# A change to a kernel

A Trainium2 kernel in raw Bass. Each change is traced through the code before it is run; then its result is given, and at the end why.

## The inputs

From the reference program:

~~~python
D_MODEL = 1024
BATCH = 1
SEQ = 512
DEPTH = 2
N_MIXERS = 2
SB_HEADS = 16
SB_HEAD_DIM = D_MODEL // SB_HEADS
SB_BLOCK = 128
RET_HEADS = 4
RET_QK_DIM = D_MODEL // RET_HEADS
RET_V_DIM = 2 * D_MODEL // RET_HEADS
RET_CHUNK = 128
ROPE_BASE = 10000.0
MLP_HIDDEN = 4 * D_MODEL
RMS_EPS = 1e-6
GN_EPS = 1e-6
N_SB_LAYERS = (DEPTH + N_MIXERS - 1) // N_MIXERS
N_RET_LAYERS = DEPTH // N_MIXERS
F32 = jnp.float32
DEPTH_2 = 1
CHUNK = 64
EPS = 1e-6
ATT_HEADS = 8
ATT_KV_HEADS = 2
ATT_HEAD_DIM = 64
IDX_HEADS = 8
IDX_HEAD_DIM = 64
TOPK_MAX = 256
Q_BLOCK = 128
MLSTM_HEADS = 4
MLSTM_QK_DIM = 64
MLSTM_V_DIM = 128
CONV_WIDTH = 4
MIX_A = ATT_HEADS * ATT_HEAD_DIM
MIX_B = MLSTM_HEADS * MLSTM_V_DIM
D_FF = 2816
D_IN = sum(SPLIT_WIDTHS)
_drawn_inputs = setup_inputs
def setup_inputs(seed=0):
    out = dict(first_inputs(seed))
    for name, value in second_inputs(seed + 1).items():
        if name != "x":
            out[name + "_2"] = value
    return out
def setup_inputs(seed=0):
    import zlib
    import numpy as np
    out = dict(_drawn_inputs(seed))
    spreads = {}
    factors = {'ffn1_norm_2': 5.055,
     'mix_norm_2': 3.714,
     'q_norm_2': 27.159,
     'k_norm_2': 27.619,
     'idx_k_norm_2': 26.335,
     'conv_b_2': 5.229,
     'b_i_2': 200.0,
     'b_f_2': 39.256,
     'm_head_norm_2': 47.407,
     'ffn2_norm_2': 21.759}
    for name, (base, spread) in spreads.items():
        noise = np.random.default_rng([zlib.crc32(name.encode()), seed]).standard_normal(out[name].shape)
        drawn = base * np.exp(spread * noise) if base else spread * noise
        out[name] = __import__('jax').numpy.asarray(drawn.astype(out[name].dtype))
    for name, factor in factors.items():
        out[name] = (out[name] * factor).astype(out[name].dtype)
    return out
~~~

## The kernel

This version passes the check below. Parts that the changes do not touch are left out, as marked.

~~~python
from contextlib import ExitStack
import numpy as np
import concourse.bass as bass
from concourse import mybir
F32 = mybir.dt.float32
F32R = mybir.dt.float32r
ALU = mybir.AluOpType
ACT = mybir.ActivationFunctionType
AX_X = mybir.AxisListType.X
SBUF_BYTES = 224 * 1024 - 32
ARENA_BYTES = 124032
P = 128
T = 512
TB = T // P
D = 1024
DC = D // P
KC = 8
EPS = 1e-6
# ... lines 19 to 24 left out
RET_HEADS, RET_QK, RET_V = 4, 256, 512
# ... lines 26 to 39 left out
MIX_STREAM = {"G": 0, "MX": 1, "MV": 5, "MO": 9, "K": 13, "Q": 15, "V": 19, "IK": 20, "IQ": 21, "GATE": 25}
# ... lines 41 to 46 left out
RET_QKV, RET_G = 8, 4
RUN_AT, N_RUN = {}, 0
# ... lines 49 to 57 left out
def slot_of(name, c=0):
    return MIX_ORDER.index((name, c))
# ... lines 60 to 75 left out
NEG_AT = [0, P, 3 * P, 6 * P]
NORMS = [("g_mix0", None), ("g_mlp0", RUN_AT["sb_out"]), ("g_mix1", RUN_AT["ret"] - DC),
# ... lines 78 to 83 stand in the diff
    return N_FINAL * DC + 2 * c + k - N_FINAL if k in (N_FINAL, N_FFN1) else k * DC + c
AHEAD_BANK = 2
# ... lines 86 to 106 left out
def pairs(eng, first, blocks, body, step=2, peel=False):
# ... lines 108 to 119 left out
def build(nc, stream, params, tables, tables_ret, tables_mix, x_in, out):
    with ExitStack() as ctx:
        where = [(nc.sbuf_base + 63) // 64 * 64]
        def sb(name, shape, dt=F32, over=None):
            size = int(np.prod(shape[1:])) * 4
            spot = where[0] if over is None else over
            t = nc.alloc_sbuf_tensor_at(name, shape, dt, offset=spot)
            if over is None:
                where[0] += (size + 31) // 32 * 32
            return t
        def sem(name):
            return ctx.enter_context(nc.semaphore(name))
        x_hi = sb("x_hi", [P, DC, T], F32R)
        x_lo = sb("x_lo", [P, DC, T], F32R)
        w_hi = sb("w_hi", [P, 2, KC, P], F32R)
        w_lo = sb("w_lo", [P, 2, KC, P], F32R)
        arena = where[0]
        top = arena + ARENA_BYTES
        where[0] = top
        h = sb("h", [P, DC, T])
        raw = sb("raw", [P, 2, KC, P])
# ... lines 141 to 157 stand in the diff
            c = PARAMS[name][0] + i
            return prm[0:rows, c:c + 1]
        where[0] = arena
        u_hi = sb("u_hi", [P, 2, KC, T], F32R)
        u_lo = sb("u_lo", [P, 2, KC, T], F32R)
        u_act = sb("u_act", [P, T])
        u = sb("u", [P, 2, T])
        sq_new = sb("sq_new", [P, T])
        std_final = sb("std_final", [P, T])
        inv_final = sb("inv_final", [P, T])
        where[0] = arena
        x_tok = sb("x_tok", [P, TB, D])
        where[0] = arena
# ... lines 171 to 187 left out
        where[0] = arena
        y_hi = sb("y_hi", [P, 2 * DC, T], F32R)
        y_lo = sb("y_lo", [P, 2 * DC, T], F32R)
        tab_ret = sb("tab_ret", [P, 2 + RET_HEADS, T])
# ... lines 192 to 210 left out
        r_sum, r_rstd = xn[:, 0], xn[:, 1]
        v_mean = sb("v_mean", [P, 2, TB])
        where[0] = arena
# ... lines 214 to 232 left out
        where[0] = mg_at
# ... lines 234 to 242 left out
        tab_mix = sb("tab_mix", [P, 6, P])
# ... lines 244 to 267 left out
        ps = ctx.enter_context(nc.psum_tensor("ps", [P, 8, T], F32))
# ... lines 269 to 286 left out
        def sig(name):
            if name not in made:
                made[name] = sem(name)
            return made[name]
        block = ctx.enter_context(nc.Block())
        @block.sync
        def _(sp):
            def load_x(i):
                cols = slice(i * D // 4, (i + 1) * D // 4)
                sp.dma_start(x_tok[:, :, cols], x_in.rearrange("(b p) d -> p b d", p=P)[:, :, cols]).then_inc(sig(f"x_in_{i}"), 16)
            def load(n):
                sp.wait_ge(lo_done, number(n, 1))
# ... lines 299 to 301 left out
            def load_as(n, block):
                sp.wait_ge(lo_done, n + 1)
                sp.dma_start(raw[:, n % 2], stream[block].rearrange("p (k m) -> p k m", m=P)).then_inc(raw_full[n % 2], 16)
# ... lines 305 to 307 left out
            def load_keys_and_gates(n):
                sp.wait_ge(lo_done, n + 1)
                index, gate = RUN_AT["mix"] + MIX_STREAM["IK"], RUN_AT["mix"] + MIX_STREAM["G"]
                part(n, 0, index, 0, IDX_DIM).then_inc(sig("parts_in"), 16)
                part(n, 64, gate, 32, 56).then_inc(sig("parts_in"), 16)
                part(n, GATE_IW, gate, 0, IDX_HEADS).then_inc(raw_full[n % 2], 16)
            def load_both_keys(n):
                sp.wait_ge(lo_done, n + 1)
# ... lines 316 to 318 left out
            def load_halves(n, block, half):
                sp.wait_ge(lo_done, n + 1)
                cols = slice(half * KC // 2 * P, (half + 1) * KC // 2 * P)
                sp.dma_start(raw[:, n % 2].rearrange("p (a k) m -> p a (k m)", a=2),
# ... lines 323 to 326 left out
            def load_run(first, last):
# ... lines 328 to 330 left out
                pairs(sp, first, (last - first) // 2 * 2, load_two)
                if (last - first) % 2:
                    load(last - 1)
            sp.dma_start(tab[:, 0], tables[:, 0]).then_inc(sig("ident_in"), 16)
            load_x(0)
            sp.dma_start(prm[:, 0:DC], params[:, 0:DC]).then_inc(sig("gain_in"), 16)
# ... lines 337 to 341 left out
            sp.dma_start(tab[:, 1:4], tables[:, 1:4]).then_inc(sig("tables_in"), 16)
# ... lines 343 to 352 stand in the diff
                    load_keys_and_gates(RUN_AT["mix"] + s)
                elif name == "KK":
# ... lines 355 to 360 left out
            for i in range(2):
                sp.wait_ge(stored[i], 16 * DC // 2)
        @block.scalar
        def _(act):
            def split_hi(n):
# ... lines 366 to 373 left out
                nc.scalar.activation(w_hi[:, slot(n)], raw[:, slot(n)], ACT.Copy).then_inc(hi_done, 1)
# ... lines 375 to 379 left out
            def chunk(k, c):
# ... lines 381 to 385 left out
                if k == N_FFN1:
                    nc.scalar.activation(x_hi[:, c], h[:, c], ACT.Copy, scale=g_both[:, c:c + 1]).then_inc(sig("xh_done"), 1)
                    for norm, gain in ((N_FINAL, 1.0), (N_FFN1, col("g_final", c))):
                        if c >= 1:
                            act.wait_ge(sig("sum_done"), square_at(norm, c - 1) + 1)
                        nc.scalar.activation(xn[:, norm - N_FINAL], h[:, c], ACT.Square, scale=gain).then_inc(sig("sq_done"), 1)
                    return
                nc.scalar.activation(x_hi[:, c], h[:, c], ACT.Copy, scale=col(name, c)).then_inc(sig("xh_done"), 1)
# ... lines 394 to 399 stand in the diff
                    nc.scalar.activation(std_final[:], ps[:, 4], ACT.Sqrt, bias=eps[:, 0:1]).then_inc(sig("std_done"), 1)
# ... lines 401 to 410 left out
            act.wait_ge(sig("consts"), 6)
            act.wait_ge(sig("tables_in"), 32)
# ... lines 413 to 416 left out
            def q_split(p):
                act.wait_ge(bank_free[slot(3 * p)], turn(3 * p, 2))
                nc.scalar.activation(q_hi[:, p % 2], sb_q[:], ACT.Copy).then_inc(sig("qh_done"), 1)
            def k_split(p):
                act.wait_ge(bank_free[slot(3 * p + 1)], turn(3 * p + 1, 2))
                nc.scalar.activation(k_hi[:, p % 2], sb_k[:], ACT.Copy).then_inc(sig("kh_done"), 1)
# ... lines 423 to 430 left out
            def sb_sp_hi(hd):
                act.wait_ge(sig("su_done"), 2 * (hd + 1))
                nc.scalar.activation(sp_hi[:, hd % 2], z_sp[:, hd % 2], ACT.Copy).then_inc(sig("sph_done"), 1)
# ... lines 434 to 436 left out
            def sb_o_hi(p):
                act.wait_ge(sig("av_done"), p + 1)
                nc.scalar.activation(o_hi[:, p], ps[:, o_bank(p)], ACT.Copy).then_inc(sig("oh_done"), 1)
# ... lines 440 to 464 left out
            def ahead_of_norm(first, k):
                for c in range(DC - 1):
                    split_hi(first + c + 2)
# ... lines 468 to 473 stand in the diff
                nc.scalar.activation(flat(u_hi[:, group % 2, at(t, scale, plus)]), u[:, plus],
                                     ACT.Copy).then_inc(sig("uh_done"), 1)
            def mlp(first, chunks_before, norm, next_norm):
                def up(n, t, group, before):
                    for i in range(2):
                        split_hi(later(n, i + 2))
                        if t is None and i == 0 and group == 0:
                            root(norm)
# ... lines 482 to 487 left out
            def ffn(first, chunks_before, norm, next_norm):
                def up(n, t, group, before):
                    split_hi(later(n, 2))
                    if t is None and group == 0:
                        root(norm)
                        if norm == N_FFN1:
# ... lines 494 to 519 left out
            def count(t, scale, plus):
                return plus if t is None else t * scale + plus
# ... lines 522 to 526 left out
            def r_value_high(t, i):
                act.wait_ge(sig("vcen_done"), count(t, 4, 4 * i + 4))
                for b in range(0, TB, 2):
                    nc.scalar.activation(rv_hi[:, b:b + 2], r_v[:, b:b + 2], ACT.Copy).then_inc(sig("rvh_done"), 1)
            def r_weight_high(t, i):
                act.wait_ge(sig("rp_done"), count(t, 4, 4 * i + 4))
                nc.scalar.activation(rp_hi, r_p[:], ACT.Copy).then_inc(sig("rph_done"), 1)
            def r_query_high(t, i):
                act.wait_ge(sig("rot_done"), count(t, 2, 2 * i + 1))
                nc.scalar.activation(rq_hi, r_q[:], ACT.Copy).then_inc(sig("rqkh_done"), 1)
            def r_key_high(t, i):
                act.wait_ge(sig("rot_done"), count(t, 2, 2 * i + 2))
                nc.scalar.activation(rk_hi, r_k[:], ACT.Copy).then_inc(sig("rqkh_done"), 1)
            def r_square(t, i):
# ... lines 541 to 546 stand in the diff
            def r_silu(n, e):
                freed(n)
                nc.scalar.activation(r_g[:, e], r_g[:, e], ACT.Silu).then_inc(sig("rgate_done"), 1)
            def r_high(t, i):
                for e in range(4):
                    act.wait_ge(sig("ry_done"), count(t, 4, 4 * i + e + 1))
                    nc.scalar.activation(flat(y_hi[:, at(t, 4, 4 * i + e)]), r_o[:, e],
                                         ACT.Copy).then_inc(sig("yh_done"), 1)
            def r_head(n, t):
                for m in range(12):
# ... lines 557 to 561 left out
                        r_weight_high(t, 0)
                    if m == 3:
# ... lines 564 to 573 stand in the diff
            def r_last(first):
                i = RET_HEADS - 1
                for m in range(RET_G + DC):
# ... lines 577 to 581 left out
                        r_weight_high(None, i)
                    if m < RET_G:
# ... lines 584 to 590 stand in the diff
            for j in range(RET_QKV):
                split_hi(RUN_AT["ret"] + j + 2)
                if j == 0:
                    root(N_MIX1)
# ... lines 595 to 599 left out
            r_last(RUN_AT["ret_out"] - RET_G)
            ahead_of_norm(RUN_AT["ret_out"] + DC, N_MLP1)
            act.wait_ge(sig("gain_done"), 1)
            mlp(RUN_AT["mlp1"], HIDDEN // P, N_MLP1, N_FFN1)
            ffn(RUN_AT["ffn1"], 2 * HIDDEN // P, N_FFN1, N_MIX)
            n0 = RUN_AT["mix"]
            def idx_square():
                nc.scalar.activation(n_sq[:], ikg[:], ACT.Square).then_inc(sig("hsq_done"), 1)
            def key_square():
                freed(n0 + slot_of("KK"))
                act.wait_ge(sig("hms_done"), 1)
                nc.scalar.activation(n_sq[:], xn[:, 0], ACT.Square).then_inc(sig("hsq_done"), 1)
            def key_twice():
                act.wait_ge(sig("hn_done"), 4)
                nc.scalar.activation(k_n[ATT_DIM:P, 0], k_n[0:ATT_DIM, 0], ACT.Copy).then_inc(sig("kd_done"), 1)
                nc.scalar.activation(k_n[0:ATT_DIM, 1], k_n[ATT_DIM:P, 1], ACT.Copy).then_inc(sig("kd_done"), 1)
# ... lines 616 to 630 left out
            def gate_high():
                act.wait_ge(sig("grow_done"), 5)
                nc.scalar.activation(g_rows[0:ML_HEADS], g_max[:], ACT.Copy).then_inc(sig("ghi_done"), 1)
            def gate_columns():
                act.wait_ge(sig("ma_in"), 1)
                rows = ps[:, 5, 0:2 * TB * ML_HEADS].rearrange("p (a b f) -> p a b f", a=2, b=TB)
                nc.scalar.activation(m_a[:, 0], rows[:, 0], ACT.Copy).then_inc(sig("ma_done"), 1)
# ... lines 638 to 643 left out
            def values_moved(c):
                act.wait_ge(sig("vt_mix"), 1 + c)
                nc.scalar.activation(m_v[:, c, :, 0:ML_V], ps[:, 5].rearrange("p (b f) -> p b f", b=TB),
                                     ACT.Copy).then_inc(sig("vt_moved"), 1)
# ... lines 648 to 650 left out
            def head_qk(h):
                act.wait_ge(sig("mqk_done"), h + 1)
                low, high = slice(0, ML_QK), slice(ML_QK, P)
                for rows in (low, high):
                    nc.scalar.activation(m_qk[rows, 0], ps[low, 0], ACT.Copy, scale=ML_QK ** -0.5).then_inc(sig("mq_moved"), 1)
                    nc.scalar.activation(m_qk[rows, 1], ps[high, 0], ACT.Copy).then_inc(sig("mq_moved"), 1)
# ... lines 657 to 676 left out
            def out_high(h):
                act.wait_ge(sig("my_done"), h + 1)
                nc.scalar.activation(yb_hi[:, h], m_y[:], ACT.Copy).then_inc(sig("yb_hi_done"), 1)
# ... lines 680 to 688 left out
            def query_copy():
                act.wait_ge(sig("qms_done"), 1)
                act.wait_ge(sig("hn_done"), 4)
                nc.scalar.activation(q_ms, ps[:, 1], ACT.Copy).then_inc(sig("qmc_done"), 1)
# ... lines 693 to 697 left out
            def att_values():
                act.wait_ge(sig("vt_mix"), 5)
                nc.scalar.activation(a_v[:].rearrange("p b f -> p (b f)"), ps[:, 5], ACT.Copy).then_inc(sig("vt_moved"), 1)
# ... lines 701 to 708 left out
            def att_turned(u):
# ... lines 710 to 715 left out
                nc.scalar.activation(p_t[:, u % 2, :, 0:seen], ps[:, 2:4, 0:seen], ACT.Copy).then_inc(sig("pt_done"), 1)
            def att_high(tb):
                act.wait_ge(sig("apv_done"), 4 * (tb + 1))
                nc.scalar.activation(ya_hi[:, :, tb * P:(tb + 1) * P], ps[:, 4 + tb % 2].rearrange("p (c f) -> p c f", c=4),
                                     ACT.Copy).then_inc(sig("ya_hi_done"), 1)
# ... lines 721 to 726 left out
            for s in range(MIX_SLOTS + DC):
# ... lines 728 to 789 left out
                if s >= MIX_SLOTS + 4:
                    for m in (2 * (s - MIX_SLOTS - 4), 2 * (s - MIX_SLOTS - 4) + 1):
                        act.wait_ge(sig("mg_done"), m + 1)
                        nc.scalar.activation(mg_hi[:, m], gates[:, 2 * m], ACT.Copy).then_inc(sig("mg_hi_done"), 1)
            ahead_of_norm(RUN_AT["w_out"], N_FFN2)
            def out_chunk(c):
# ... lines 796 to 798 left out
                nc.scalar.activation(out_tok[:, c % 2], ps[:, c % 2], ACT.Copy).then_inc(sig("out_ready"), 1)
# ... lines 800 to 802 left out
            ffn(RUN_AT["ffn2"], 2 * HIDDEN // P + D_FF // P, N_FFN2, None)
        @block.vector
        def _(dve):
# ... lines 806 to 809 left out
            def split_lo(n):
# ... lines 811 to 813 left out
                nc.vector.tensor_tensor(w_lo[:, slot(n)], raw[:, slot(n)], w_hi[:, slot(n)].bitcast(F32),
                                        ALU.subtract).then_inc(lo_done, 1)
# ... lines 816 to 818 left out
            def count(t, scale, plus):
                return plus if t is None else t * scale + plus
            def scaled(n, dst, scale=1.0, op=ALU.mult):
# ... lines 822 to 827 stand in the diff
                nc.vector.scalar_tensor_tensor(out=x_lo[:, c], in0=h[:, c], scalar=gain,
                                               in1=x_hi[:, c].bitcast(F32), op0=ALU.mult,
                                               op1=ALU.subtract).then_inc(sig("xl_done"), 1)
# ... lines 831 to 852 left out
            dve.wait_ge(sig("tables_in"), 32)
            dve.wait_ge(sig("consts"), 6)
# ... lines 855 to 857 left out
            def q_split(p):
                dve.wait_ge(sig("qh_done"), p + 1)
                nc.vector.tensor_tensor(q_lo[:, p % 2], sb_q[:], q_hi[:, p % 2].bitcast(F32),
                                        ALU.subtract).then_inc(sig("ql_done"), 1)
            def k_split(p):
                dve.wait_ge(sig("kh_done"), p + 1)
                nc.vector.tensor_tensor(k_lo[:, p % 2], sb_k[:], k_hi[:, p % 2].bitcast(F32),
                                        ALU.subtract).then_inc(sig("kl_done"), 1)
# ... lines 866 to 870 left out
            def sb_later(hd):
                sp = z_sp[:, hd % 2]
                dve.wait_ge(sig("sp_done"), hd + 1)
                nc.vector.tensor_tensor(sp[:, SUM_0A:SUM_0B].rearrange("p (a f) -> p a f", a=2),
                                        sp[:, S_AT[2]:S_AT[2] + 2 * P].rearrange("p (a f) -> p a f", a=2),
                                        sp[:, S_AT[1] + P:S_AT[1] + 5 * P].rearrange("p (a f) -> p a f", a=2)[:, :, 0:P],
                                        ALU.add).then_inc(sig("su_done"), 1)
                dve.wait_ge(sig("su_done"), 2 * hd + 1)
                nc.vector.tensor_tensor(sp[:, SUM_0B:SP_COLS], sp[:, S_AT[1] + 2 * P:S_AT[1] + 3 * P], sp[:, SUM_1:SUM_0B],
                                        ALU.add).then_inc(sig("su_done"), 1)
            def sb_sp_lo(hd):
                i = hd % 2
                dve.wait_ge(sig("sph_done"), hd + 1)
                nc.vector.tensor_tensor(sp_lo[:, i], z_sp[:, i], sp_hi[:, i].bitcast(F32),
                                        ALU.subtract).then_inc(sig("spl_done"), 1)
            def sb_o_lo(p):
                dve.wait_ge(sig("oh_done"), p + 1)
                nc.vector.tensor_tensor(o_lo[:, p], ps[:, o_bank(p)], o_hi[:, p].bitcast(F32),
                                        ALU.subtract).then_inc(sig("ol_done"), 1)
# ... lines 890 to 895 left out
            nc.vector.tensor_copy(tab_r[:], tab[:, 0:3]).then_inc(sig("tabr_done"), 1)
# ... lines 897 to 902 stand in the diff
                split_lo(n + 1)
# ... lines 904 to 936 left out
            def residual_of_norm(first, k, scale=1.0):
# ... lines 938 to 940 left out
                    low(k, c)
# ... lines 942 to 947 stand in the diff
                                                   op0=ALU.mult, op1=ALU.mult).then_inc(sig("final_done"), 1)
# ... lines 949 to 951 left out
            residual_of_norm(RUN_AT["sb_out"], N_MLP0)
            def hidden_lo(t, scale, plus, done, group):
                dve.wait_ge(sig("uh_done"), done)
                nc.vector.tensor_tensor(flat(u_lo[:, group % 2, at(t, scale, plus)]), u[:, plus],
                                        flat(u_hi[:, group % 2, at(t, scale, plus)]).bitcast(F32),
                                        ALU.subtract).then_inc(sig("ul_done"), 1)
            def mlp(first, chunks_before, norm, next_norm):
                def up(n, t, group, before):
                    for i in range(2):
                        if t is None and i == 0 and group == 0:
                            split_lo(later(n, 2))
                            inverse(norm)
# ... lines 964 to 1049 left out
            def r_decay(t, i):
                dve.wait_ge(sig("rs_done"), count(t, 1, i + 1))
                for kb in range(TB):
                    nc.vector.tensor_tensor(r_p[:, S_AT[kb]:S_AT[kb] + seen_by(kb)], s_flat[:, S_AT[kb]:S_AT[kb] + seen_by(kb)],
                                            flat(tab_ret[:, at(t, 1, 2 + i), 0:seen_by(kb)]), ALU.mult).then_inc(sig("rp_done"), 1)
            def r_value_low(t, i):
                for b in range(0, TB, 2):
                    dve.wait_ge(sig("rvh_done"), count(t, 2, 2 * i + b // 2 + 1))
                    nc.vector.tensor_tensor(rv_lo[:, b:b + 2], r_v[:, b:b + 2], rv_hi[:, b:b + 2].bitcast(F32),
                                            ALU.subtract).then_inc(sig("rvl_done"), 1)
            def r_weight_low(t, i):
                dve.wait_ge(sig("rph_done"), count(t, 1, i + 1))
                nc.vector.tensor_tensor(rp_lo[:], r_p[:], rp_hi.bitcast(F32), ALU.subtract).then_inc(sig("rpl_done"), 1)
            def r_query_low(t, i):
                dve.wait_ge(sig("rqkh_done"), count(t, 2, 2 * i + 1))
                nc.vector.tensor_tensor(rq_lo[:], r_q[:], rq_hi.bitcast(F32), ALU.subtract).then_inc(sig("rqkl_done"), 1)
            def r_key_low(t, i):
                dve.wait_ge(sig("rqkh_done"), count(t, 2, 2 * i + 2))
                nc.vector.tensor_tensor(rk_lo[:], r_k[:], rk_hi.bitcast(F32), ALU.subtract).then_inc(sig("rqkl_done"), 1)
            def r_squares(t, i):
                for e in range(1, 4):
                    dve.wait_ge(sig("rsq_done"), count(t, 4, 4 * i + e + 1))
# ... lines 1072 to 1077 stand in the diff
            def r_normed(t, i):
                step("rrstd_done", count(t, 1, i + 1))
# ... lines 1080 to 1086 left out
            def r_low(t, i):
                for e in range(4):
                    dve.wait_ge(sig("yh_done"), count(t, 4, 4 * i + e + 1))
                    nc.vector.tensor_tensor(flat(y_lo[:, at(t, 4, 4 * i + e)]), r_o[:, e],
                                            flat(y_hi[:, at(t, 4, 4 * i + e)]).bitcast(F32), ALU.subtract).then_inc(sig("yl_done"), 1)
            def r_head(n, t):
# ... lines 1093 to 1098 left out
                rotate(n, r_q, t, 2, between=decayed, ahead=lambda: r_weight_low(t, 0))
                rotate(later(n, 2), r_k, t, 3)
                for j in range(4):
                    r_value(later(n, 4 + j), t, 1, j)
                    split_lo(later(n, 6 + j))
                    if j == 0:
                        r_squares(t, 0)
# ... lines 1106 to 1111 stand in the diff
                r_inverse(t, 0)
                for e in range(4):
# ... lines 1114 to 1122 left out
            def r_last(first):
                i = RET_HEADS - 1
                for e in range(RET_G):
# ... lines 1126 to 1133 left out
                for c in range(DC):
                    n = first + RET_G + c
                    nc.vector.tensor_tensor(h[:, c], product(n), h[:, c], ALU.add).then_inc(bank_free[slot(n)], 1)
# ... lines 1137 to 1152 stand in the diff
            for j in range(4):
                r_value(first + 4 + j, None, 0, j)
# ... lines 1155 to 1162 left out
            r_last(RUN_AT["ret_out"] - RET_G)
            residual_of_norm(RUN_AT["ret_out"] + DC, N_MLP1)
# ... lines 1165 to 1167 left out
            mlp(RUN_AT["mlp1"], HIDDEN // P, N_MLP1, N_FFN1)
            ffn(RUN_AT["ffn1"], 2 * HIDDEN // P, N_FFN1, N_MIX)
            n0 = RUN_AT["mix"]
# ... lines 1171 to 1177 stand in the diff
                                      tab_mix_r[0:ML_HEADS, 0:ML_HEADS].bitcast(F32)).then_inc(sig("tabm_done"), 1)
                nc.vector.tensor_copy(ident_m[:], ident).then_inc(sig("tabm_done"), 1)
# ... lines 1180 to 1189 left out
            def gate_scan():
                total, first = g_sum[0:ML_HEADS], g_li[0:ML_HEADS]
                dve.wait_ge(sig("gexp_done"), 2)
                nc.vector.scalar_tensor_tensor(out=g_lf[:], in0=g_lf[:], scalar=0.0, in1=total, op0=ALU.min,
                                               op1=ALU.subtract).then_inc(sig("grow_done"), 1)
# ... lines 1195 to 1198 left out
                nc.vector.tensor_tensor(g_a[:], first, total, ALU.subtract).then_inc(sig("grow_done"), 1)
# ... lines 1200 to 1203 left out
            def gate_low():
                dve.wait_ge(sig("ghi_done"), 1)
                nc.vector.tensor_tensor(g_rows[32:32 + ML_HEADS], g_max[:], g_rows[0:ML_HEADS].bitcast(F32),
                                        ALU.subtract).then_inc(sig("glo_done"), 1)
# ... lines 1208 to 1339 left out
            def att_low(tb):
                dve.wait_ge(sig("ya_hi_done"), tb + 1)
                part = slice(tb * P, (tb + 1) * P)
                nc.vector.tensor_tensor(ya_lo[:, :, part], ps[:, 4 + tb % 2].rearrange("p (c f) -> p c f", c=4),
                                        ya_hi[:, :, part].bitcast(F32), ALU.subtract).then_inc(sig("ya_lo_done"), 1)
# ... lines 1345 to 1364 left out
            def merged_low(m):
                dve.wait_ge(sig("mg_hi_done"), m + 1)
                nc.vector.tensor_tensor(mg_lo[:, m], gates[:, 2 * m], mg_hi[:, m].bitcast(F32), ALU.subtract).then_inc(
# ... lines 1368 to 1421 left out
        def _(pool):
            for t, value in ((mean_d, 1 / D), (mean_v, 1 / RET_V), (one, 1.0), (neg_one, -1.0), (eps[:, 0:1], EPS), (eps[:, 1:2], EPS * EPS)):
                nc.gpsimd.memset(t, value).then_inc(sig("consts"), 1)
# ... lines 1425 to 1432 left out
            def head_low(h):
                pool.wait_ge(sig("yb_hi_done"), h + 1)
                nc.gpsimd.tensor_tensor(yb_lo[:, h], m_y[:], yb_hi[:, h].bitcast(F32), ALU.subtract).then_inc(sig("yb_lo_done"), 1)
            def add_square(k, c):
                total, square = (sq_sum, xn[:, c % 2]) if k not in (N_FINAL, N_FFN1) else (
                    (sq_sum, sq_new)[k - N_FINAL], xn[:, k - N_FINAL])
                pool.wait_ge(sig("sq_done"), square_at(k, c) + 1)
                if c == 0:
                    nc.gpsimd.tensor_copy(total[:], square).then_inc(sig("sum_done"), 1)
                else:
                    pool.wait_ge(sig("sum_done"), square_at(k, c - 1) + 1)
                    nc.gpsimd.tensor_tensor(total[:], total[:], square, ALU.add).then_inc(sig("sum_done"), 1)
# ... lines 1445 to 1451 stand in the diff
                        head_low(h)
# ... lines 1453 to 1456 left out
                elif k != N_FFN1:
# ... lines 1458 to 1460 left out
        def _(pe):
            pe.sem_inc(mm_done, 2)
            def bank_is_free(n):
                if ahead(later(n, -2)):
# ... lines 1465 to 1493 stand in the diff
                bank_is_free(n)
                pe.wait_ge(hi_done, number(n, 1))
                s, made = slot(n), split_norms.index(k) * DC
                for c in range(DC):
                    pe.wait_ge(sig("xh_done"), made + c + 1)
                    nc.tensor.matmul(ps[:, gemm_bank(n)], w_hi[:, s, c], x_hi[:, c], start=(c == 0), stop=False)
                    if c:
                        pe.wait_ge(sig("xl_done"), made + c)
                        nc.tensor.matmul(ps[:, gemm_bank(n)], w_hi[:, s, c - 1], x_lo[:, c - 1], start=False, stop=False)
                pe.wait_ge(lo_done, number(n, 3))
                for c in range(DC):
                    nc.tensor.matmul(ps[:, gemm_bank(n)], w_lo[:, s, c], x_hi[:, c], start=False, stop=False)
# ... lines 1506 to 1512 stand in the diff
                pe.wait_ge(sig(f"x_in_{c // 2}"), 16)
# ... lines 1514 to 1518 left out
            def first_product(n, c, w, x):
                return nc.tensor.matmul(ps[:, gemm_bank(n)], w[:, n, c], x[:, c], start=(c == 0 and w is w_hi and x is x_hi),
                                        stop=(c == DC - 1 and x is x_lo), skip_group_check=True)
            def high_of_x(n, chunks):
                pe.wait_ge(hi_done, n + 1)
                for c in chunks:
                    pe.wait_ge(sig("xh_done"), c + 1)
                    first_product(n, c, w_hi, x_hi)
            def low_of_weights(n):
                pe.wait_ge(lo_done, n + 3)
                for c in range(DC):
                    first_product(n, c, w_lo, x_hi)
# ... lines 1531 to 1548 left out
            pe.wait_ge(sig("consts"), 6)
# ... lines 1550 to 1552 left out
            pe.wait_ge(sig("tables_in"), 32)
# ... lines 1554 to 1621 left out
            pe.wait_ge(sig("tabr_done"), 2)
            o_first = RUN_AT["sb_out"]
            early = range(DC - 1)
            for p in range(DC):
# ... lines 1626 to 1639 left out
                if p + 1 < DC:
                    of_x(n + 2)
# ... lines 1642 to 1644 left out
            def run(first, blocks, hi, lo, kc=KC):
                def two(n, _):
                    dense(n, hi, lo, kc)
                    dense(later(n, 1), hi, lo, kc)
                pairs(pe, first, blocks, two)
            run(o_first + 2, DC - 2, lambda k: o_hi[:, k], lambda k: o_lo[:, k])
            def groups(sizes, first, chunks_before, per_chunk, norm):
                n = first
                for g in range(len(sizes) + 1):
                    if g < len(sizes):
                        new = 4 if g == 0 else 0
# ... lines 1656 to 1662 stand in the diff
                        b = (g - 1) % 2
                        pe.wait_ge(sig("ul_done"), chunks_before + sum(sizes[:g]))
                        if n + DC < N_RUN:
                            run(n, DC, lambda k: u_hi[:, b, k], lambda k: u_lo[:, b, k], sizes[g - 1])
                        else:
                            for c in range(DC):
                                dense(n + c, lambda k: u_hi[:, b, k], lambda k: u_lo[:, b, k], sizes[g - 1])
# ... lines 1670 to 1673 left out
            groups(MLP_GROUPS, RUN_AT["mlp0"], 0, 1, N_MLP0)
# ... lines 1675 to 1691 left out
            def r_out(t, i):
                pe.wait_ge(sig("rpl_done"), count(t, 1, i + 1))
                pe.wait_ge(sig("rvl_done"), count(t, 2, 2 * i + 2))
                for e in range(4):
                    for kb in range(TB):
                        c = S_AT[kb]
                        for j, (v, p) in enumerate(((rv_hi, rp_hi), (rv_hi, rp_lo), (rv_lo, rp_hi))):
                            last = nc.tensor.matmul(ps[:, e, kb * P:T], v[:, kb, e * P:(e + 1) * P], p[:, c:c + seen_by(kb)],
# ... lines 1700 to 1707 stand in the diff
                    if m == 0 and t is None:
                        pe.wait_ge(sig("rv_done"), 3)
                        r_turn(later(n, -1), 3)
                    if m == 0:
# ... lines 1712 to 1718 stand in the diff
                            pe.wait_ge(sig("rv_done"), count(t, 4, m - 1))
                        r_turn(later(n, m - 1), m - 5)
            def r_last(first):
                i = RET_HEADS - 1
                for e in range(RET_G):
                    of_x(first + e)
                    if e == 0:
                        r_scores(None, i)
                r_out(None, i)
                for c in range(DC):
# ... lines 1729 to 1742 stand in the diff
                    r_turn(first + j - 1, j - 5)
            pairs(pe, first + RET_QKV, 12 * (RET_HEADS - 1), r_head, step=12, peel=True)
            r_last(RUN_AT["ret_out"] - RET_G)
            pe.wait_ge(sig("yl_done"), 2 * DC)
            run(RUN_AT["ret_out"] + DC, DC, lambda k: y_hi[:, DC + k], lambda k: y_lo[:, DC + k])
            groups(MLP_GROUPS, RUN_AT["mlp1"], HIDDEN // P, 1, N_MLP1)
            groups(FFN_GROUPS, RUN_AT["ffn1"], 2 * HIDDEN // P, 2, N_FFN1)
            n0 = RUN_AT["mix"]
# ... lines 1751 to 1897 left out
            def of_pair(j):
# ... lines 1899 to 1907 left out
                hi, lo = (yb_hi, yb_lo) if j < 4 else (ya_hi, ya_lo)
                for half, bank in enumerate((GEMM_BANK + slot(n), slot(n))):
                    if j == 0 and half:
                        pe.wait_ge(sig("arow_done"), 2 * ATT_UNITS)
                    for k in range(4):
                        for i, (w, x) in enumerate(((w_hi, hi), (w_hi, lo), (w_lo, hi))):
# ... lines 1914 to 1916 left out
            for s in range(MIX_SLOTS + DC):
# ... lines 1918 to 1924 stand in the diff
                    moved(n0)
                    turn_chunk(ikg).then_inc(sig("iw_turned"), 1)
# ... lines 1927 to 2108 left out
~~~

## The check

Each version is built for the chip and then run in the instruction-level simulator with its race detector on. The run must end, and the outputs must be finite and agree with the reference within bounds. A version can fail by a data race, a semaphore race, a deadlock, NaN or inf, wrong values, a read of memory that it has not written, or a refusal by the build. The simulator fills memory that was never written with NaN and refuses most reads of bytes that still belong to an earlier tile.

## Change 1, to the kernel above

~~~diff
--- before.py
+++ after.py
@@ -78,6 +78,7 @@
          ("g_mlp1", RUN_AT["mlp1"] - DC), ("g_final", RUN_AT["ffn1"] - DC), ("ffn1_norm", RUN_AT["ffn1"] - DC),
          ("mix_norm", RUN_AT["mix"] - DC), ("ffn2_norm", RUN_AT["w_out"])]
 N_MIX0, N_MLP0, N_MIX1, N_MLP1, N_FINAL, N_FFN1, N_MIX, N_FFN2 = range(8)
+TWO_PART = (N_MLP0, N_MIX1, N_MLP1, N_MIX, N_FFN2)
 def norm_turn(k):
     return {N_FFN1: N_FINAL, N_FINAL: N_FFN1}.get(k, k) + 1
 def square_at(k, c):
@@ -141,17 +142,24 @@
         prm = sb("prm", [P, n_param])
         tab = sb("tab", [P, 4, P])
         ident, neg_tri, strict, head_mean = (tab[:, i] for i in range(4))
+        ones_at = where[0]
         ones = sb("ones", [P, 4, P])
+        mean_r = sb("mean_r", [P, 2, P], F32R, over=ones_at)
         mean_d, mean_v, one, neg_one = (ones[:, i] for i in range(4))
         eps_mean_d = neg_one
         eps = sb("eps", [P, 2])
         g_both = sb("g_both", [P, 2 * DC])
+        std_at = where[0]
         std = sb("std", [P, T])
+        sum_hi = sb("sum_hi", [P, T], F32R, over=std_at)
         rstd = sb("rstd", [P, T], over=top - T * 4)
         u_sum = rstd
         sq_sum = rstd
+        sq_lo = sb("sq_lo", [P, T], F32R, over=top - T * 4)
         inv = sb("inv", [P, T])
+        xn_at = where[0]
         xn = sb("xn", [P, 2, T])
+        r_sum_lo = sb("r_sum_lo", [P, T], F32R, over=xn_at)
         out_tok = xn
         assert where[0] <= SBUF_BYTES
         def col(name, i=0, rows=P):
@@ -343,10 +351,10 @@
             sp.dma_start(prm[:, DC:n_param], params[:, DC:n_param]).then_inc(sig("tables_in"), 16)
             load_run(2, RUN_AT["ret"] - DC)
             sp.wait_ge(sig("ul_done"), HIDDEN // P)
-            sp.dma_start(tab_ret[:], tables_ret).then_inc(sig("tables_ret_in"), 16)
+            sp.dma_start(tab_ret[:], tables_ret).then_inc(sig("tables_in"), 16)
             load_run(RUN_AT["ret"] - DC, RUN_AT["mlp1"] + DC)
             sp.wait_ge(mm_done, RUN_AT["mlp1"] + 2 + 1)
-            sp.dma_start(tab_mix[:], tables_mix).then_inc(sig("tables_mix_in"), 16)
+            sp.dma_start(tab_mix[:], tables_mix).then_inc(sig("tables_in"), 16)
             load_run(RUN_AT["mlp1"] + DC, RUN_AT["mix"])
             for s, (name, c) in enumerate(MIX_ORDER):
                 if name == "IKG":
@@ -394,6 +402,10 @@
                 if c >= 2:
                     act.wait_ge(sig("sum_done"), k * DC + c - 1)
                 nc.scalar.activation(xn[:, c % 2], h[:, c], ACT.Square).then_inc(sig("sq_done"), 1)
+            def sum_high(k):
+                if k in TWO_PART:
+                    act.wait_ge(sig("sum_done"), (k + 1) * DC)
+                    nc.scalar.activation(sum_hi[:], sq_sum[:], ACT.Copy).then_inc(sig("msh_done"), 1)
             def root(k):
                 act.wait_ge(sig("ms_done"), norm_turn(k))
                 if k == N_FINAL:
@@ -468,6 +480,7 @@
                     chunk(k, c)
                 chunk(k, DC - 1)
                 split_hi(first + DC + 1)
+                sum_high(k)
             ahead_of_norm(RUN_AT["sb_out"], N_MLP0)
             def hidden_hi(t, scale, plus, done, group):
                 act.wait_ge(sig("u_done"), done)
@@ -541,6 +554,9 @@
                 for e in range(4):
                     act.wait_ge(sig("rav_done"), count(t, 4, 4 * i + e + 1))
                     nc.scalar.activation(r_o[:, e], ps[:, e], ACT.Square).then_inc(sig("rsq_done"), 1)
+            def r_sum_high(t, i):
+                act.wait_ge(sig("rsum_done"), count(t, 3, 3 * i + 3))
+                nc.scalar.activation(sum_hi[:], r_sum, ACT.Copy).then_inc(sig("rsumh_done"), 1)
             def r_root(t, i):
                 act.wait_ge(sig("rvar_done"), count(t, 1, i + 1))
                 nc.scalar.activation(std[:], ps[:, 5], ACT.Sqrt, bias=eps[:, 0:1]).then_inc(sig("rstd_in"), 1)
@@ -564,10 +580,11 @@
                         r_square(t, 0)
                     if m == 4:
                         r_query_high(t, 1)
-                    if m == 5:
-                        r_root(t, 0)
+                    if m == 4:
+                        r_sum_high(t, 0)
                     if m == 6:
                         r_key_high(t, 1)
+                        r_root(t, 0)
                     if m >= 8:
                         r_silu(later(n, m), m - 8)
                 r_high(t, 0)
@@ -584,7 +601,9 @@
                         r_silu(first + m, m)
                     if m == RET_G - 1:
                         r_square(None, i)
-                    if m == RET_G + 1:
+                    if m == RET_G:
+                        r_sum_high(None, i)
+                    if m == RET_G + 2:
                         r_root(None, i)
                     if m == RET_G + 4:
                         r_high(None, i)
@@ -822,6 +841,10 @@
                 nc.vector.scalar_tensor_tensor(out=dst, in0=product(n), scalar=scale, in1=inv[:], op0=op,
                                                op1=ALU.mult).then_inc(bank_free[slot(n)], 1)
             split_norms = [k for k in range(len(NORMS)) if k != N_FINAL]
+            def sum_low(k):
+                if k in TWO_PART:
+                    dve.wait_ge(sig("msh_done"), TWO_PART.index(k) + 1)
+                    nc.vector.tensor_tensor(sq_lo[:], sq_sum[:], sum_hi[:].bitcast(F32), ALU.subtract).then_inc(sig("msl_done"), 1)
             def low(k, c):
                 dve.wait_ge(sig("xh_done"), split_norms.index(k) * DC + c + 1)
                 gain = g_both[:, c:c + 1] if k == N_FFN1 else col(NORMS[k][0], c)
@@ -897,6 +920,7 @@
             nc.vector.tensor_copy(neg_one_r[:], neg_one).then_inc(sig("tabr_done"), 1)
             scaled(2, sb_v[:])
             split_lo(3)
+            nc.vector.tensor_copy(mean_r[:], ones[:, 0:2]).then_inc(sig("tabr_done"), 1)
             for p in range(DC):
                 a, b = 2 * p, 2 * p + 1
                 n = 3 * (p + 1)
@@ -942,6 +966,7 @@
                 add_product(first + DC - 1, h[:, DC - 1], scale)
                 low(k, DC - 1)
                 split_lo(first + DC + 1)
+                sum_low(k)
             def residual_of_final(first, scale):
                 for c in range(DC):
                     nc.vector.scalar_tensor_tensor(out=h[:, c], in0=h[:, c], scalar=col("g_final", c), in1=inv_final[:],
@@ -1072,6 +1097,9 @@
                     if e > 1:
                         step("rsum_done", count(t, 3, 3 * i + e - 1))
                     nc.vector.tensor_tensor(r_sum, r_sum if e > 1 else r_o[:, 0], r_o[:, e], ALU.add).then_inc(sig("rsum_done"), 1)
+            def r_sum_low(t, i):
+                dve.wait_ge(sig("rsumh_done"), count(t, 1, i + 1))
+                nc.vector.tensor_tensor(r_sum_lo[:], r_sum, sum_hi[:].bitcast(F32), ALU.subtract).then_inc(sig("rsuml_done"), 1)
             def r_inverse(t, i):
                 dve.wait_ge(sig("rstd_in"), count(t, 1, i + 1))
                 nc.vector.reciprocal(r_rstd, std[:]).then_inc(sig("rrstd_done"), 1)
@@ -1106,6 +1134,7 @@
                     else:
                         r_values(t, 1, j - 1)
                     if j == 1:
+                        r_sum_low(t, 0)
                         r_query_low(t, 1)
                     if j == 3:
                         r_key_low(t, 1)
@@ -1137,16 +1166,17 @@
                     split_lo(n + 2)
                     if c == 0:
                         r_squares(None, i)
-                    if c == 2:
+                    if c == 1:
+                        r_sum_low(None, i)
+                    if c == 3:
                         r_inverse(None, i)
-                    if c == 3:
                         r_normed(None, i)
                     if c == 4:
                         r_gated(None, i)
                     if c == 5:
                         r_low(None, i)
             s_flat = ps[:, 0:3].rearrange("p a b -> p (a b)")
-            dve.wait_ge(sig("tables_ret_in"), 16)
+            dve.wait_ge(sig("tables_in"), 48)
             first = RUN_AT["ret"]
             rotate(first, r_q, None, 0)
             rotate(first + 2, r_k, None, 1)
@@ -1171,7 +1201,7 @@
             def moved(n):
                 dve.wait_ge(bank_free[slot(n)], turn(n, 2))
             def tables():
-                dve.wait_ge(sig("tables_mix_in"), 16)
+                dve.wait_ge(sig("tables_in"), 64)
                 nc.vector.tensor_copy(tab_mix_r[:, 0:5], tab_mix[:, 0:5]).then_inc(sig("tabm_done"), 1)
                 step("tabm_done", 1)
                 nc.vector.tensor_copy(tab_mix_r[32:32 + ML_HEADS, 0:ML_HEADS],
@@ -1445,7 +1475,7 @@
             for k in range(len(NORMS)):
                 if k == N_MLP0:
                     pool.wait_ge(sig("tabr_done"), 2)
-                    nc.gpsimd.memset(eps_mean_d, EPS / D).then_inc(sig("eps_mean_done"), 1)
+                    nc.gpsimd.memset(eps_mean_d, EPS / D).then_inc(sig("consts"), 1)
                 if k == N_FFN2:
                     mix_constants()
                     for h in range(ML_HEADS):
@@ -1465,29 +1495,36 @@
                     pe.wait_ge(bank_free[slot(n)], turn(n))
                 elif not ahead(n):
                     pe.wait_ge(bank_free[slot(n)], turn(n, 1))
-            def dense(n, hi, lo, kc=KC):
+            def dense(n, hi, lo, kc=KC, between=None):
                 pe.wait_ge(hi_done, number(n, 1))
                 bank_is_free(n)
                 s = slot(n)
                 for k in range(kc):
                     for i, x in enumerate((hi, lo)):
                         nc.tensor.matmul(ps[:, gemm_bank(n)], w_hi[:, s, k], x(k), start=(k == 0 and i == 0), stop=False)
+                if between is not None:
+                    between()
                 pe.wait_ge(lo_done, number(n, 3))
                 for k in range(kc):
                     last = nc.tensor.matmul(ps[:, gemm_bank(n)], w_lo[:, s, k], hi(k), start=False, stop=(k == kc - 1))
                 last.then_inc(mm_done, 1)
             def count(t, scale, plus):
                 return plus if t is None else t * scale + plus
-            def of_x(n):
-                dense(n, lambda k: x_hi[:, k], lambda k: x_lo[:, k])
+            def of_x(n, between=None):
+                dense(n, lambda k: x_hi[:, k], lambda k: x_lo[:, k], between=between)
             split_norms = [k for k in range(len(NORMS)) if k != N_FINAL]
             def mean_square(k):
                 pe.wait_ge(sig("sum_done"), (k + 1) * DC)
                 if k == N_FFN1:
-                    pe.wait_ge(sig("eps_mean_done"), 1)
+                    pe.wait_ge(sig("consts"), 7)
                     nc.tensor.matmul(ps[:, 5], mean_d, sq_new[:], start=True, stop=False)
                     nc.tensor.matmul(ps[:, 5], eps_mean_d, sq_sum[:], start=False, stop=True).then_inc(sig("ms_done"), 1)
                     nc.tensor.matmul(ps[:, 4], mean_d, sq_sum[:], start=True, stop=True).then_inc(sig("ms_done"), 1)
+                elif k in TWO_PART:
+                    pe.wait_ge(sig("tabr_done"), 3)
+                    pe.wait_ge(sig("msl_done"), TWO_PART.index(k) + 1)
+                    nc.tensor.matmul(ps[:, 5], mean_r[:, 0], sum_hi[:], start=True, stop=False)
+                    nc.tensor.matmul(ps[:, 5], mean_r[:, 0], sq_lo[:], start=False, stop=True).then_inc(sig("ms_done"), 1)
                 else:
                     nc.tensor.matmul(ps[:, 5], mean_d, sq_sum[:], start=True, stop=True).then_inc(sig("ms_done"), 1)
             def of_new_x(n, k):
@@ -1506,7 +1543,8 @@
                 pe.wait_ge(sig("xl_done"), made + DC)
                 last = nc.tensor.matmul(ps[:, gemm_bank(n)], w_hi[:, s, DC - 1], x_lo[:, DC - 1], start=False, stop=True)
                 last.then_inc(mm_done, 1)
-                mean_square(k)
+                if k not in TWO_PART:
+                    mean_square(k)
             def turn_block(dst, src):
                 return nc.tensor.transpose(dst, src, ident)
             def turn_x(c):
@@ -1656,7 +1694,7 @@
                         if g == 0:
                             of_new_x(n, norm)
                             for i in range(1, new):
-                                of_x(n + i)
+                                of_x(n + i, (lambda: mean_square(norm)) if i == 1 and norm in TWO_PART else None)
                         run(n + new, sizes[g] * per_chunk - new, lambda k: x_hi[:, k], lambda k: x_lo[:, k])
                         n += sizes[g] * per_chunk
                     if g >= 1:
@@ -1700,8 +1738,9 @@
                                                     start=(kb == 0 and j == 0), stop=(kb == TB - 1 and j == 2))
                     last.then_inc(sig("rav_done"), 1)
             def r_variance(t, i):
-                pe.wait_ge(sig("rsum_done"), count(t, 3, 3 * i + 3))
-                nc.tensor.matmul(ps[:, 5], mean_v, r_sum, start=True, stop=True).then_inc(sig("rvar_done"), 1)
+                pe.wait_ge(sig("rsuml_done"), count(t, 1, i + 1))
+                nc.tensor.matmul(ps[:, 5], mean_r[:, 1], sum_hi[:], start=True, stop=False)
+                nc.tensor.matmul(ps[:, 5], mean_r[:, 1], r_sum_lo[:], start=False, stop=True).then_inc(sig("rvar_done"), 1)
             def r_head(n, t):
                 for m in range(12):
                     of_x(later(n, m))
@@ -1712,7 +1751,7 @@
                         r_scores(t, 0)
                     if m == 3:
                         r_out(t, 0)
-                    if m == 5:
+                    if m == 6:
                         r_variance(t, 0)
                     if 5 <= m < 9:
                         if m >= 6:
@@ -1729,14 +1768,14 @@
                     if c == 0:
                         pe.wait_ge(sig("yl_done"), DC)
                     dense(first + RET_G + c, lambda k: y_hi[:, k], lambda k: y_lo[:, k])
-                    if c == 1:
+                    if c == 2:
                         r_variance(None, i)
             first = RUN_AT["ret"]
             for j in range(8):
                 if j == 0:
                     of_new_x(first, N_MIX1)
                 else:
-                    of_x(first + j)
+                    of_x(first + j, (lambda: mean_square(N_MIX1)) if j == 1 else None)
                 if j >= 5:
                     if j >= 6:
                         pe.wait_ge(sig("rv_done"), j - 5)
@@ -1918,7 +1957,7 @@
                 if s == 0:
                     of_new_x(n0, N_MIX)
                 elif s < MIX_SLOTS:
-                    of_x(n0 + s)
+                    of_x(n0 + s, (lambda: mean_square(N_MIX)) if s == 1 else None)
                 else:
                     of_pair(s - MIX_SLOTS)
                 if s == 2:
~~~

### Trace

1. Hunks in order.
- `TWO_PART` tuple added.
- `mean_r` overlays `ones[:, 0:2]`, `sum_hi` overlays `std`, `sq_lo` overlays `sq_sum`, `r_sum_lo` overlays `xn[:, 0]`. No new bytes.
- SP: `tab_ret` and `tab_mix` now increment `tables_in`.
- ACT: `sum_high` is added at the end of `ahead_of_norm`; `r_sum_high` is added; `r_root` moves from m==5 to m==6, and in `r_last` from RET_G+1 to RET_G+2.
- DVE: `sum_low`, `mean_r` copy (third `tabr_done`), `r_sum_low`, shifted `r_inverse`, new wait values 48 and 64.
- Pool: the `eps_mean_d` memset now increments `consts`.
- PE: `between` in `dense`, two-matmul `mean_square` and `r_variance` in bank 5, later positions.

2. Can the merged `tables_in` meet a wait early? `tab[:, 1:4]` and `prm` give 32, as the passing waits require. The third DMA is issued behind `sp.wait_ge(sig("ul_done"), HIDDEN // P)`. `ul_done` comes from DVE after `uh_done` from ACT and products from PE, and each of those three has passed its `tables_in` 32 wait by then. So 32 cannot be filled by the third DMA. The Trainium skill's page on DMA warns about two DMAs in flight on one semaphore: partial increments mix. Here DVE's 48 wait precedes `rotate`, and the fourth DMA waits for `mm_done` in mlp1, whose inputs follow that rotation. So `tab_ret` has landed before `tab_mix` starts. Values 32, 48, 64 are each reached by one set of increments.

3. Does `consts` at 7 disturb waits at 6? The initial loop has six memsets on Pool. The seventh waits `tabr_done` 2, which DVE gives after its own wait for 6. The seventh comes later from the same engine and cannot stand in for one of the six in PE's and ACT's waits for 6. `consts` 7 then names only the `eps_mean_d` write.

4. `nc.vector.tensor_copy(mean_r[:], ones[:, 0:2])` rewrites `mean_d` and `mean_v` in place. Could PE still be reading `mean_d` for N_MIX0? The copy follows `scaled(2, sb_v[:])` on DVE, which multiplies by `inv`, derived from `std`, written by `root`, which waits `ms_done`. The read is finished. Source and destination coincide exactly, so the split ports of a 2-port copy each rewrite their own elements. 1/1024 and 1/512 are powers of two, so rounding changes nothing, and N_FFN1's plain `mean_d` still reads the right value. PE's `tabr_done` 3 wait covers the first use of `mean_r`; the older waits at 2 still mean the first two copies, in DVE order, and Pool's memset touches index 3 only.

5. Norm chain, k = N_MLP0. ACT waits `sum_done` 16, writes `sum_hi`, `msh_done` 1. DVE waits 1, computes `sq_lo` over `sq_sum` element for element, `msl_done` 1. ACT's read of `sq_sum` is closed by `msh_done`. PE reads both, and the second matmul raises `ms_done`; matmuls complete in order, so the first has read `sum_hi`. `root` waits `ms_done` before writing `std` over it. The earlier `std` was read by DVE's reciprocal before the residual adds that lead to `sum_done`. The next Pool write of `sq_sum` needs squares made from `h`, far behind `ms_done`. Indices: N_MLP0, N_MIX1, N_MLP1, N_MIX, N_FFN2 run in that order, so waits 1 to 5 match. N_FFN1 skips both helpers and PE's branch alike.

6. Does every two-part norm get `sum_high` and `sum_low`? MLP0, MLP1 and FFN2 are printed calls. MIX1 and MIX are passed as `next_norm`; the ends of `mlp` and `ffn` are left out, and the printed helpers take `k` and `scale` generally.

7. Can the later `mean_square` deadlock? Take n = first+DC. PE finishes `of_new_x(n)`, then `dense(n+1)` needs `hi_done` for n+1: `split_hi(first + DC + 1)` precedes `sum_high`. Its bank needs no wait: n+1 is an ahead block and n-1 is not, so `bank_is_free` emits none. `split_lo(first + DC + 1)` also precedes `sum_low`, so nothing upstream waits on `ms_done`. ACT then does `split_hi(n+2)`, needing `mm_done` of n, already raised, before `root`; DVE's `split_lo(later(n, 2))` before `inverse` likewise. In ret, j==1 and in mix, s==1 place it similarly, and `root(N_MIX1)` follows `split_hi` of j=0. At mix s==2 `moved(n0)` needs n0 scaled by `inv`, so bank 5 is read before reuse there.

8. Two accumulation groups are open on PE together: bank 5 and the gemm bank. The skill's page on PSUM confines a `first_mm` clear to its own bank, and the gemm block's bank is not 5, since N_MIX0 and `root` keep bank 5 live across gemm blocks. Both operands are F32R, each produced by an ACT or DVE write to an F32R view. High plus low keeps the sum's precision.

9. Retention, head iteration m. ACT m==3 `r_square`; DVE j=0 `r_squares` needs block n+4 and hi n+6, which ACT gives at the start of m==4, before `r_sum_high`. ACT m==4 then waits `rsum_done` 3. DVE j=1 needs hi n+7, ACT m==5, after `r_sum_high`: no cycle. `r_values(t,1,0)` needs PE's turn at m==5, before the m==6 variance. `r_sum_low` raises `rsuml_done`, PE m==6 runs, ACT m==6 does split n+8, `r_key_high`, `r_root`. DVE j=2 needs hi n+8, issued before `r_root`; j=3 needs hi n+9, after it, and `rvar_done` depends only on j=1. `r_inverse` follows the loop. Per-head counts are 1 for `rsumh_done`, `rsuml_done` and `rvar_done`, matching `count(t, 1, i + 1)`.

10. Reuse across heads: `sum_hi` of the next head is written after `rsum_done`, which DVE raises after its earlier reciprocal of `std`. `r_sum` is rewritten only after `r_inverse`, behind `rvar_done`, so PE has read `r_sum_lo`. The bank of `r_turn` is left out; the printed lines show no turn into bank 5 between variance and root.

11. `r_last`: ACT m==4 `r_sum_high` needs DVE c=0, which needs hi first+6, given at the start of m==4. DVE c=1 needs hi first+7 at m==5. PE c==2 variance needs c=1. ACT m==6 splits first+8, then roots. DVE c=2 needs first+8 only; c=3 needs first+9, ACT m==7, after the root. `r_high` at m==8 needs DVE c=4, whose `split_lo` needs hi first+10 from the start of m==8. The chain ends.

12. No fault appears in the printed lines. The riskiest access is `sum_hi` over `std`; `act.wait_ge(sig("ms_done"), norm_turn(k))` and the `rvar_done` wait close it. Residual doubt lies in the unseen `r_turn` bank and the unseen tails of `mlp` and `ffn`. The forecast is a pass.

Verdict before the run: it passes the check (chance of passing: 82 in 100).

### Result

The version read memory that it had not written, or went out of bounds.

~~~text
RuntimeError: Attempt to read data for sbuf tensor ones_57 (id: 14) accessed memory that's potentially conflicting with
  - mean_r_58 (line 127, 
~~~

## Trying a fix

The message refuses a read through `ones` (57 is its name suffix, 14 its id) of bytes conflicting with `mean_r`; 127 belongs to `mean_r` and is the allocation line in `sb`. The text is cut there, so the reader is not named. The change lays `mean_r` over `ones[:, 0:2]`, and the third `tabr_done` copy makes those bytes `mean_r`'s. No printed line writes them through `ones` again. N_MIX0 reads `mean_d` before that copy, but N_FFN1 reads it twice in `mean_square`, long after. Step 4 argued only that the value stays right. The repair reads the same bytes through their new owner: `mean_r[:, 0].bitcast(F32)` in both matmuls, with no new bytes and the fp32 arithmetic kept. The other printed overlays are rewritten through a name before being read through it.

~~~diff
--- before.py
+++ after.py
@@ -1518,7 +1518,7 @@
                 if k == N_FFN1:
                     pe.wait_ge(sig("consts"), 7)
-                    nc.tensor.matmul(ps[:, 5], mean_d, sq_new[:], start=True, stop=False)
+                    nc.tensor.matmul(ps[:, 5], mean_r[:, 0].bitcast(F32), sq_new[:], start=True, stop=False)
                     nc.tensor.matmul(ps[:, 5], eps_mean_d, sq_sum[:], start=False, stop=True).then_inc(sig("ms_done"), 1)
-                    nc.tensor.matmul(ps[:, 4], mean_d, sq_sum[:], start=True, stop=True).then_inc(sig("ms_done"), 1)
+                    nc.tensor.matmul(ps[:, 4], mean_r[:, 0].bitcast(F32), sq_sum[:], start=True, stop=True).then_inc(sig("ms_done"), 1)
                 elif k in TWO_PART:
                     pe.wait_ge(sig("tabr_done"), 3)
~~~

Both late reads now go through `mean_r`, which wrote the bytes, and PE has passed `tabr_done` 3 at N_MLP0. The value 1/1024 is exact in F32R, so N_FFN1 is unchanged, and no count or space moves. Risks remain: a left-out line may also read `mean_d` or `mean_v` late, the overlapping copy itself may be what is refused, or a later race was hidden. A pass is more likely than not. Chance of passing: 70 in 100.

The patched version passed the check.

The pass confirms that no refused read is left on the run's path, so no left-out line there reads `mean_d` or `mean_v` too late, and the in-place copy itself is accepted. The two changed lines were run together, so neither is proven alone. The patch only quiets the check: the same bytes are read in the same order, and nothing of the change is given up. The patched version was not run on a chip.

## Why change 1 failed

The deciding rule is the check's own: most reads through one tensor are refused while another tensor's later write holds the bytes. Before the change `ones` was the last writer of its first two blocks, so a late read of `mean_d` was accepted. By the code a chip would read the same value either way: only the checker objects.

The trace in hindsight. Step 4 went wrong in passing the read with "N_FFN1's plain `mean_d` still reads the right value": the value is right, but the simulator refuses the read. It checked the value and the order, and assumed that an address suffices. The check's statement on bytes of an earlier tile, together with `over=ones_at`, the `mean_r` copy and the unchanged line `nc.tensor.matmul(ps[:, 5], mean_d, sq_new[:], ...)`, pointed to the refusal before the run. Step 1 had listed the overlay, and the N_FFN1 branch stands as context in the diff; step 5 passed it with "N_FFN1 skips both helpers and PE's branch alike".

Step 12's "No fault appears in the printed lines" falls with step 4, since the overlay, the copy and the old read are all printed. It ranked `sum_hi` over `std` as the riskiest access. That pair is rewritten under each name before each read, whereas no printed line rewrites `ones[:, 0]` through `ones` after the copy.

Step 6 says "MLP0, MLP1 and FFN2 are printed calls", which goes too far: for FFN2 only ACT's `ahead_of_norm` call is printed, and DVE's call stands in left-out lines, as do the `mlp` calls that would pass N_MIX1. This did not cause the failure.

Step 7 says that `split_lo(first + DC + 1)` precedes `sum_low`, so that nothing upstream waits on `ms_done`; the printed order supports that, and the patched version keeps it.

To carry over. When a change overlays a new tensor on an existing one and writes it, list every later read through the old name or its aliases that no new write through that name precedes; an equal value in the same bytes does not satisfy this simulator's ownership check.
